# A change to a kernel

A Trainium2 kernel in raw Bass. Each change is traced through the code before it is run; then its result is given, and at the end why.

## The inputs

From the reference program:

~~~python
D_MODEL = 1024
BATCH = 1
SEQ = 512
DEPTH = 1
CHUNK = 64
MEM_LEN = 256
EPS = 1e-6
S5_WIDTH = D_MODEL // 2
S5_GROUP_DIM = 16
S5_GROUPS = S5_WIDTH // S5_GROUP_DIM
S5_STATE = 64
SGU_WIDTH = D_MODEL // 2
SGU_GROUPS = 4
SGU_GROUP_DIM = SGU_WIDTH // SGU_GROUPS
SGU_BLOCK = 2 * CHUNK
XA_HEADS = 4
XA_HEAD_DIM = 128
XA_WIDTH = XA_HEADS * XA_HEAD_DIM
N_BRANCHES = 3
D_FF = -(-8 * D_MODEL // (3 * 256)) * 256
SPLITS = (S5_WIDTH, S5_WIDTH + SGU_WIDTH, S5_WIDTH + 2 * SGU_WIDTH,
          S5_WIDTH + 2 * SGU_WIDTH + XA_WIDTH)
IN_WIDTH = S5_WIDTH + 2 * SGU_WIDTH + XA_WIDTH + N_BRANCHES * D_MODEL
kernel_name = "hybrid_s5_gmlp_memxattn_block"
~~~

The reference program's inputs, by name, type and shape:

~~~text
x: float32 [1, 512, 1024]
mem: float32 [1, 256, 1024]
g_mix: float32 [1, 1024]
w_in: float32 [1, 1024, 5120]
b_gate: float32 [1, 3072]
a_re: float32 [1, 32, 64]
a_im: float32 [1, 32, 64]
log_dt: float32 [1, 32]
bm_re: float32 [1, 32, 64, 16]
bm_im: float32 [1, 32, 64, 16]
cm_re: float32 [1, 32, 16, 64]
cm_im: float32 [1, 32, 16, 64]
d_skip: float32 [1, 512]
w_glu: float32 [1, 512, 512]
b_glu: float32 [1, 512]
g_sgu: float32 [1, 512]
beta_sgu: float32 [1, 512]
w_s: float32 [1, 4, 128, 128]
b_s: float32 [1, 4, 128]
g_mem: float32 [1, 1024]
w_kv: float32 [1, 1024, 1024]
w_a_out: float32 [1, 512, 1024]
w_b_out: float32 [1, 512, 1024]
w_c_out: float32 [1, 512, 1024]
w_out: float32 [1, 1024, 1024]
g_ffn: float32 [1, 1024]
w_gate: float32 [1, 1024, 2816]
w_up: float32 [1, 1024, 2816]
w_down: float32 [1, 2816, 1024]
g_final: float32 [1024]
~~~

## The kernel

This version passes the check below. Parts that the changes do not touch are left out, as marked.

~~~python
from contextlib import ExitStack
import concourse.bass as bass
import numpy as np
from concourse import mybir
P = 128
D = 1024
T = 512
M = 256
KD = D // P
WB = 512
KB = WB // P
FF = 2816
KF = FF // P
HEADS = 4
EPS = 1e-6
SCALE = 128.0 ** -0.5
TILE = 1024
# ... lines 18 to 30 left out
T_FF = T_WO + KD
T_DN = T_FF + 4 * (KF // 2)
TILES = T_DN + KF
WARM_UP = 10
RAW = 2
NS = 2
C_GMIX, C_GMEM, C_GFFN, C_GFIN = 0, 8, 16, 24
C_BGATE = 32
C_BGLU = C_BGATE + 24
C_ID = C_BGLU + 4
# ... lines 41 to 43 left out
C_BIM = C_BRE + 256
C_CRE = C_BIM + 256
C_CIM = C_CRE + 256
C_D = C_CIM + 256
N_SMALL = C_D + 16
TWO_PI = 2 * np.pi
ROUNDER = 12582912.0
PI_HI = 6.28125
PI_MID = float(np.float32(round((TWO_PI - PI_HI) * 2 ** 20) / 2 ** 20))
# ... lines 53 to 59 stand in the diff
    ALU = mybir.AluOpType
    AX = mybir.AxisListType.X
    ds = bass.ds
    with ExitStack() as ctx:
        def sem(name):
            return ctx.enter_context(nc.semaphore(name))
        base = (nc.sbuf_base + 63) // 64 * 64
        def at(name, off, shape, dt=F):
            return nc.alloc_sbuf_tensor_at(name, shape, dt, offset=off)
# ... lines 69 to 71 left out
        o_x = o_lo + NS * 4096
        o_h = o_x + 16384
        o_a = o_h + 32768
# ... lines 75 to 79 left out
        o_g = o_f + 8192
        o_uc = o_g + 6144
        o_s = o_uc + 8192
        o_d = o_s + (N_SMALL * 4 + 63) // 64 * 64
        raw = at("raw", o_raw, [P, RAW, TILE])
        w_hi = at("w_hi", o_hi, [P, NS, TILE], R)
        w_lo = at("w_lo", o_lo, [P, NS, TILE], R)
        xT = at("xT", o_x, [P, KD, T])
        bpow = [at(f"bpow{i}", o_x + 4096 * i, [P, L, BLOCKS, 16]) for i in range(2)]
# ... lines 89 to 97 stand in the diff
        memf = at("memf", o_a, [P, KD, M])
        qT = at("qT", o_a, [P, HEADS, T])
        kT = at("kT", o_a + 8192, [P, HEADS, M])
        vM = at("vM", o_a + 12288, [P, 2, WB])
        mgf = at("mgf", o_a, [P, KD, T])
        vtok = at("vtok", o_b, [P, 4, WB])
        mtok = at("mtok", o_b, [P, 2, D])
        ug = at("ug", o_b + 8192, [P, KB, T])
# ... lines 106 to 112 left out
        ca = [[at(f"ca{j}_{i}", o + 2560 * i, [P, ROUND, L + 1, CH]) for i in range(2)]
              for j, o in enumerate((o_b + 8192, o_u))]
# ... lines 115 to 133 left out
        act_hi = at("act_hi", o_a, [P, KF, T], R)
        act_lo = at("act_lo", o_a + KF * T * 4, [P, KF, T], R)
        assert o_a + 2 * KF * T * 4 == o_e
        xtok = at("xtok", o_e, [P, 4, D])
# ... lines 138 to 142 left out
        std = at("std", o_e + 10240, [P, T])
# ... lines 144 to 155 left out
        small = at("small", o_s, [P, N_SMALL])
        s5p = at("s5p", o_d, [P, 20, BLOCKS])
        o_d2 = o_d + 1280
        ones = at("ones", o_d2, [P, P])
        rstd = at("rstd", o_d2 + 512, [P, T])
        o_d3 = o_d2 + 2560
        (eps, hbias, tstd, trstd, mtstd, mtrstd, tssq) = (
            at(n, o_d3 + 128 * i, shape) for i, (n, shape) in enumerate((
                ("eps", [P, 1]), ("hbias", [P, 28]), ("tstd", [P, 4]), ("trstd", [P, 4]),
                ("mtstd", [P, 2]), ("mtrstd", [P, 2]), ("tssq", [P, 6]))))
        assert o_d3 + 128 * 7 <= nc.sbuf_usable_end, o_d3 + 128 * 7 - nc.sbuf_usable_end
        (stats, mv, vrs, vstd, smx, snm, ssum, srec) = (
            at(n, o_s + (4 * C_BRE + 63) // 64 * 64 + 128 * i, shape) for i, (n, shape) in enumerate((
                ("stats", [P, 4, 6]), ("mv", [P, 4, 2]), ("vrs", [P, 4]), ("vstd", [P, 4]),
                ("smx", [P, 16]), ("snm", [P, 16]), ("ssum", [P, 16]), ("srec", [P, 16]))))
        bank = [ctx.enter_context(nc.psum_tensor(f"bank{i}", [P, T], F)) for i in range(8)]
        ident = small[:, C_ID:C_ID + P]
        def fv(t):
            return t.bitcast(F)
        def flat(ap):
            return ap.rearrange("p a b -> p (a b)")
        def sems(names):
            return [sem(n) for n in names.split()]
        raw_loaded = [sem(f"raw_loaded{i}") for i in range(RAW)]
        first_loaded = [sem(f"first_loaded{i}") for i in range(4)]
        w_rounded, w_ready, w_half, first_rounded = sems("w_rounded w_ready w_half first_rounded")
        w_used = sem("w_used")
        x_loaded = [sem(f"x_loaded{i}") for i in range(4)]
        vec_loaded, small_loaded, mem_loaded, sgu_loaded, last_loaded = sems(
# ... lines 185 to 187 left out
        consts, wst_masked, warm_set, hbias_ready = sems("consts wst_masked warm_set hbias_ready")
        dve_step = sem("dve_step")
        norms = {n: dict(zip(("sq", "sum", "ssq", "std", "hi", "lo"),
                             sems(" ".join(f"{n}_{k}" for k in ("sq", "sum", "ssq", "std", "hi", "lo")))))
                 for n in ("x", "m", "f")}
        tok_sq, tok_std, diag_x, diag_m, wide_x, wide_m, rstd_ready, mrstd_ready = sems(
            "tok_sq tok_std diag_x diag_m wide_x wide_m rstd_ready mrstd_ready")
        za_taken, zv_taken, zq_taken, k_taken, v_taken, zu_scaled, zu_ready = sems(
            "za_taken zv_taken zq_taken k_taken v_taken zu_scaled zu_ready")
        var_ready, vstd_ready, vln_ready = sems("var_ready vstd_ready vln_ready")
        sgu_done, sgu_taken, yb_f, yb_hi_s, yb_lo_s = sems("sgu_done sgu_taken yb_f yb_hi_s yb_lo_s")
        sc_done, mx_ready, exp_done, p_ready = sems("sc_done mx_ready exp_done p_ready")
        pt_done, pt_act, pt_dve, pv_done, o_hi_s, o_lo_s = sems("pt_done pt_act pt_dve pv_done o_hi_s o_lo_s")
        dt_ready, ang_ready, trig_ready = sems("dt_ready ang_ready trig_ready")
        j1_g, j1_th, j1_merge = sems("j1_g j1_th j1_merge")
        uc_ready, pow_ready, pads_ready, ba_ready, ca_ready = sems("uc_ready pow_ready pads_ready ba_ready ca_ready")
        gt_done, gt_ready, toep_ready, vin_done, st_ready, y_done, y_taken = sems(
            "gt_done gt_ready toep_ready vin_done st_ready y_done y_taken")
        ya_hi_s, ya_lo_s, glu_th, y2_f, y2_hi_s, y2_lo_s = sems("ya_hi_s ya_lo_s glu_th y2_f y2_hi_s y2_lo_s")
# ... lines 207 to 220 stand in the diff
        SCORE_BANK, PT_BANK = (0, 2, 0, 0), (2, 2, 0, 2)
# ... lines 222 to 228 stand in the diff
                self.eng, self.s, self.base, self.n = eng, s, 0, 0
            def go(self, ins):
                ins.then_inc(self.s, 1)
                self.n += 1
            def wait(self):
                self.eng.wait_ge(self.s, self.base + self.n)
            def link(self, ins):
                self.go(ins)
                self.wait()
# ... lines 238 to 245 left out
        def _(sp):
            def load_weights(s, t, tile):
                sp.dma_start(raw[:, s, :], tile).then_inc(raw_loaded[s], 16)
            def load_x(i):
                sp.dma_start(xT[:, 2 * i:2 * i + 2, :], xt_d[:, 2 * i:2 * i + 2, :]).then_inc(x_loaded[i], 16)
            def load_first(t, j):
                c = slice(j * TILE // 2, (j + 1) * TILE // 2)
                sp.dma_start(raw[:, t, c], w_d[t, :, c]).then_inc(first_loaded[2 * t + j], 16)
            def next_weights(t):
                sp.wait_ge(w_ready, t + 1 - RAW)
                load_weights(t % RAW, t, w_d[t, :, :])
            sp.dma_start(small[:, 0:C_BRE], small_d[:, 0:C_BRE]).then_inc(vec_loaded, 16)
# ... lines 258 to 266 left out
            for t in range(4):
                sp.dma_start(xtok[:, t, :], xtok_d[:, t, :]).then_inc(xtok_loaded[t], 16)
            next_weights(3)
            sp.dma_start(small[:, C_BRE:N_SMALL], small_d[:, C_BRE:N_SMALL]).then_inc(small_loaded, 16)
            next_weights(4)
            sp.dma_start(memf[:, :, :], mem_d).then_inc(mem_loaded, 16)
            sp.dma_start(mtok[:, :, :], mtok_d).then_inc(mtok_loaded, 16)
            next_weights(5)
            sp.dma_start(sgu[:, :, :], sgu_d).then_inc(sgu_loaded, 16)
            for t in range(6, T_WO):
                next_weights(t)
                if t == T_J2 - 2:
                    sp.wait_ge(ba_ready, ROUNDS)
                    sp.wait_ge(ca_ready, ROUNDS)
                    for i in range(4):
                        load_x(i)
            with nc.sync.Fori(T_WO // RAW, TILES // RAW - 1) as i:
                for s in range(RAW):
                    sp.wait_ge(w_ready, i * RAW + (s + 1 - RAW))
                    load_weights(s, i * RAW + s, w_d[ds(i * RAW + s, 1), :, :].rearrange("a p n -> p (a n)"))
# ... lines 287 to 301 stand in the diff
            nc.gpsimd.memset(eps[:, :], EPS).then_inc(consts, 1)
            def low_weights(s, t, rounded=None):
                pool.wait_ge(w_rounded, t - 1 if rounded is None else rounded)
                nc.gpsimd.tensor_tensor(w_lo[:, s, :], raw[:, s, :], fv(w_hi[:, s, :]),
                                        ALU.subtract).then_inc(w_ready, 1)
            def low_half(s, j):
                c = slice(j * TILE // 2, (j + 1) * TILE // 2)
                return nc.gpsimd.tensor_tensor(w_lo[:, s, c], raw[:, s, c], fv(w_hi[:, s, c]), ALU.subtract)
            def low_weights_in_halves(s, t):
                pool.wait_ge(w_rounded, t - 1)
                for j, done in enumerate((w_half, w_ready)):
                    low_half(s, j).then_inc(done, 1)
            for t in range(NS):
                for j, done in enumerate((w_half, w_ready)):
# ... lines 316 to 321 left out
            nc.gpsimd.affine_select(out=wst, in_=wst, pattern=[[0, 4], [1, P]], compare_op=ALU.is_ge,
                                    fill=0.0, base=0, channel_multiplier=-1).then_inc(wst_masked, 1)
            for t in range(T_QK + 4, T_J1):
                low_weights_in_halves(t % NS, t)
            with nc.gpsimd.Fori(T_J1 // NS, TILES // NS - 1) as i:
                for s in range(NS):
                    low_weights(s, i * NS + s)
            pool.wait_ge(w_rounded, TILES - 3)
# ... lines 330 to 352 stand in the diff
                slot = t % NS
                act.wait_ge(raw_loaded[slot], 16 * (per // 2) * m + 16 * (t // 2))
                act.wait_ge(w_used, per * m + (t + 1 - NS))
                nc.scalar.activation(w_hi[:, slot, :], raw[:, slot, :], ACT.Copy).then_inc(w_rounded, 1)
            def round_first(t, j):
                c = slice(j * TILE // 2, (j + 1) * TILE // 2)
                act.wait_ge(first_loaded[2 * t + j], 16)
                nc.scalar.activation(w_hi[:, t, c], raw[:, t, c], ACT.Copy).then_inc(first_rounded, 1)
            def root(out, src):
                return nc.scalar.activation(out, src, ACT.Sqrt, bias=eps[:, 0:1], scale=1.0 / D)
            def round_tile(s, dst, src, gain, k):
                nc.scalar.activation(dst[:, k, :], src[:, k, :], ACT.Copy,
                                     scale=small[:, gain + k:gain + k + 1]).then_inc(s["hi"], 1)
            def round_x(i):
                act.wait_ge(x_loaded[i], 16)
                for k in (2 * i, 2 * i + 1):
                    round_tile(norms["x"], h_hi, xT, C_GMIX, k)
            def token_square(x, t, col):
                nc.scalar.activation(x[:, t, :], x[:, t, :], ACT.Square, accum_out=tssq[:, col:col + 1]
                                     ).then_inc(tok_sq, 1)
            act.wait_ge(consts, 1)
            nc.scalar.activation(tstd[:, 0:1], ones[:, 0:1], ACT.Exp)
            act.wait_ge(vec_loaded, 16)
            nc.scalar.activation(s5p[:, 0, :], small[:, C_LDT:C_LDT + 16], ACT.Exp).then_inc(dt_ready, 1)
# ... lines 377 to 395 left out
            root(tstd[:, :], tssq[:, 0:4]).then_inc(tok_std, 1)
            round_weights(T_ZV)
            act.wait_ge(mem_loaded, 16)
            for k in range(KD):
                round_tile(norms["m"], m_hi, memf, C_GMEM, k)
# ... lines 401 to 405 left out
            root(mtstd[:, :], tssq[:, 4:6]).then_inc(tok_std, 1)
            def chunked(q):
                for j in range(L):
                    src = uT[32 * q:32 * q + 32, :, :].rearrange("p m (c j) -> p m c j", j=L)
                    dst = uc[32 * j:32 * j + 32, :, :].rearrange("p (m q) c -> p m q c", q=ROUND)
                    nc.scalar.activation(dst[:, :, q, :], src[:, :, :, j], ACT.Copy).then_inc(uc_ready, 1)
# ... lines 412 to 419 left out
            act.wait_ge(w_used, T_ZV + 4)
            for c in range(4):
                nc.scalar.activation(vtok[:, c, :], bank[4 + c][:, :], ACT.Gelu_apprx_tanh,
                                     scale=trstd[:, c:c + 1]).then_inc(zv_taken, 1)
# ... lines 424 to 426 left out
            nc.scalar.activation(vstd[:, :], mv[:, :, 1], ACT.Sqrt, bias=eps[:, 0:1]).then_inc(vstd_ready, 1)
# ... lines 428 to 431 left out
            def softmax_exp(h):
                for tt in range(4):
# ... lines 434 to 438 left out
                    nc.scalar.activation(prob[:, i % 8, :], bank[b][:, (tt % 2) * M:(tt % 2 + 1) * M], ACT.Exp,
                                         bias=snm[:, i:i + 1], scale=SCALE, accum_out=ssum[:, i:i + 1]
# ... lines 441 to 444 left out
            def take_pt(h):
# ... lines 446 to 448 left out
                nc.scalar.activation(pT[:, h % 2, 0, :], bank[PT_BANK[h]][:, :], ACT.Copy).then_inc(pt_act, 1)
            def round_o(h):
                act.wait_ge(pv_done, h + 1)
                nc.scalar.activation(o_hiT[:, h, :], bank[4 + h % 2][:, :], ACT.Copy).then_inc(o_hi_s, 1)
            def round_yb(g):
                act.wait_ge(yb_f, g + 1)
                nc.scalar.activation(yb_hi[:, g, :], ug[:, g, :], ACT.Copy).then_inc(yb_hi_s, 1)
# ... lines 456 to 481 left out
            nc.scalar.mul(hbias[:, :], small[:, C_BGATE:C_BGATE + 28], 0.5).then_inc(hbias_ready, 1)
# ... lines 483 to 498 left out
            def spread_c(m):
                if m >= 2:
                    act.wait_ge(y_done, m - 1)
                for i, c0 in enumerate((C_CRE, C_CIM)):
                    for g in range(2):
                        pr, ch = slice(64 * g, 64 * g + 64), slice(16 * g, 16 * g + 16)
                        first = small[pr, c0:c0 + 256].rearrange("p (b h) -> p b h", h=16)[:, 4 * m:4 * m + 4, :]
# ... lines 506 to 543 left out
            def round_merged(g):
                act.wait_ge(j2_m, g + 1)
                nc.scalar.activation(mg_hi[:, g, :], mf[:, g % 2, :], ACT.Copy).then_inc(j2_hi, 1)
            def glu(t):
                act.wait_ge(w_used, T_GLU + t + 1)
# ... lines 549 to 552 left out
                for c in (2 * t, 2 * t + 1):
                    act.wait_ge(y2_f, c + 1)
                    nc.scalar.activation(y2_hi[:, c, :], y2f[:, c % 2, :], ACT.Copy).then_inc(y2_hi_s, 1)
# ... lines 556 to 562 left out
            for c in range(KB):
                nc.scalar.activation(ya_hi[:, c, :], yaf[:, c, :], ACT.Copy).then_inc(ya_hi_s, 1)
# ... lines 565 to 589 left out
            s = norms["f"]
            for k in range(KD):
                round_weights(T_WO + k + 2)
                act.wait_ge(x1_ready, k + 5)
                round_tile(s, h_hi, xT, C_GFFN, k)
                act.wait_ge(s["sum"], max(k, 1))
                nc.scalar.activation(sq[:, k % 2, :], xT[:, k, :], ACT.Square).then_inc(s["sq"], 1)
            round_weights(T_FF + 2)
            act.wait_ge(s["ssq"], 1)
            root(std[:, :], bank[4][:, :]).then_inc(s["std"], 1)
            with nc.scalar.Fori(0, KF // 2) as i:
                def round_hidden(n):
                    act.wait_ge(ff_act, 2 * i + (n + 1))
                    nc.scalar.activation(act_hi[:, ds(2 * i + n, 1), :], actf[:, n:n + 1, :], ACT.Copy
# ... lines 604 to 610 left out
                round_weights(T_FF + 5, i, 4)
                round_hidden(1)
                round_weights(T_FF + 6, i, 4)
            with nc.scalar.Fori(0, KF // 2 - 3) as i:
                for j in range(2):
                    round_weights(T_DN + 3 + j, i, 2)
            round_weights(T_DN + KF - 3)
            act.wait_ge(last_loaded, 16)
# ... lines 619 to 650 stand in the diff
            steps = Steps(dve, dve_step)
            go, link = steps.go, steps.link
            def tt(out, a, b, op):
                return V.tensor_tensor(out, a, b, op)
            def low_tile(s, hi, lo, src, gain, k):
                dve.wait_ge(s["hi"], k + 1)
                V.scalar_tensor_tensor(lo[:, k, :], src[:, k, :], small[:, gain + k:gain + k + 1], fv(hi[:, k, :]),
                                       ALU.mult, ALU.subtract).then_inc(s["lo"], 1)
# ... lines 659 to 661 left out
            are, aim = small[:, C_ARE:C_ARE + 16], small[:, C_AIM:C_AIM + 16]
# ... lines 663 to 667 left out
            link(tt(TH, aim, DT, ALU.mult))
            link(V.tensor_scalar(T0, TH, 1.0 / TWO_PI, ROUNDER, ALU.mult, ALU.add))
            link(V.tensor_scalar(T1, T0, ROUNDER, None, ALU.subtract))
            link(V.scalar_tensor_tensor(T0, T1, -PI_HI, TH, ALU.mult, ALU.add))
            link(V.scalar_tensor_tensor(T2, T1, -PI_MID, T0, ALU.mult, ALU.add))
            link(V.scalar_tensor_tensor(T0, T1, -PI_LO, T2, ALU.mult, ALU.add))
            link(V.tensor_scalar(RR, T0, SIN_MAX, -SIN_MAX, ALU.min, ALU.max))
            link(V.tensor_scalar(T1, RR, -1.0, None, ALU.mult))
            link(tt(T2, T1, RR, ALU.max))
            V.tensor_scalar(RC, T2, -1.0, HALF_PI, ALU.mult, ALU.add).then_inc(ang_ready, 1)
            for k in range(KD):
                if k % 2 == 0:
                    dve.wait_ge(x_loaded[k // 2], 16)
                low_tile(norms["x"], h_hi, h_lo, xT, C_GMIX, k)
# ... lines 682 to 687 left out
            go(V.tensor_scalar(T2, ARE, -1.0, None, ALU.add))
            link(tt(T3, T0, T1, ALU.add))
            link(V.reciprocal(T4, T3))
# ... lines 691 to 693 left out
            link(tt(T3, T0, T1, ALU.add))
            link(tt(FRE, T3, T4, ALU.mult))
# ... lines 696 to 698 left out
            link(tt(T3, T0, T1, ALU.subtract))
# ... lines 700 to 729 left out
            dve.wait_ge(w_used, 1)
# ... lines 731 to 740 left out
            V.tensor_copy(rstd[:, :], bank[7][:, :]).then_inc(rstd_ready, 1)
            dve.wait_ge(rstd_ready, 1)
            for c in range(KB):
                dve.wait_ge(w_used, T_ZA + c + 1)
                tt(uT[:, c, :], bank[c][:, :], rstd[:, :], ALU.mult).then_inc(za_taken, 1)
# ... lines 746 to 781 left out
            def take_qk(c):
                dve.wait_ge(w_used, T_QK + 2 * c + 1)
                tt(qT[:, c, :], bank[c][:, :], rstd[:, :], ALU.mult).then_inc(zq_taken, 1)
                dve.wait_ge(w_used, T_QK + 2 * c + 2)
                tt(kT[:, c, :], bank[4 + c][:, 0:M], mrstd[:, :], ALU.mult).then_inc(k_taken, 1)
            def normalize_v(c):
                link(V.scalar_tensor_tensor(vtok[:, c, :], vtok[:, c, :], mv[:, c, 0:1], sgu[:, 0, :],
                                            ALU.subtract, ALU.mult))
                V.scalar_tensor_tensor(vtok[:, c, :], vtok[:, c, :], vrs[:, c:c + 1], sgu[:, 1, :],
                                       ALU.mult, ALU.add).then_inc(vln_ready, 1)
# ... lines 792 to 829 left out
            def scale_u(c):
                dve.wait_ge(w_used, T_VU + 2 * c + 2)
                tt(ug[:, c, :], bank[6 + c % 2][:, :], rstd[:, :], ALU.mult).then_inc(zu_scaled, 1)
            def add_mix_bias(g):
# ... lines 834 to 837 left out
                bias = sgu[:, 2, g * P:(g + 1) * P].unsqueeze(1).to_broadcast([P, 4, P])
                tt(th[:, g % 2, :].rearrange("p (b t) -> p b t", b=4),
                   bank[b][:, :].rearrange("p (b t) -> p b t", b=4), bias, ALU.add).then_inc(sgu_taken, 1)
# ... lines 841 to 860 left out
            dve.wait_ge(w_used, T_VU + 7)
# ... lines 862 to 889 left out
            for m in range(ROUNDS):
                t0 = T_J1 + 6 * m
                blocks = slice(4 * m, 4 * m + 4)
                def scale_gate(n, idx):
                    dve.wait_ge(w_used, t0 + (0, 1, 3, 4)[idx] + 1)
                    dve.wait_ge(j1_merge, 4 * m + (0, 0, 1, 2)[idx])
                    tt(th[:, n, :], bank[n][:, :], rstd[:, :], ALU.mult).then_inc(j1_g, 1)
                def merge(first, n):
                    val = 4 * m + (0 if first else 2) + n + 1
                    dve.wait_ge(w_used, t0 + (3 if first else 6))
# ... lines 900 to 912 left out
                for i in range(2):
                    V.tensor_copy(flat(gt[i][:, :, :]), bank[4 + i][:, :]).then_inc(gt_ready, 1)
# ... lines 915 to 952 left out
                tt(st[1][:, :, 1:NC], q0, q2, ALU.add).then_inc(st_ready, 1)
# ... lines 954 to 956 left out
            def scale_gate0(g):
                dve.wait_ge(w_used, J2_TILE[g] + 1)
                if g >= 4:
                    dve.wait_ge(j2_prod, g - 3)
                tt(zg[:, g % 4, :], bank[G_BANK[g % 4]][:, :], rstd[:, :], ALU.mult).then_inc(j2_g, 1)
            def merge0(g):
                dve.wait_ge(w_used, J2_OUT[g // 2] + 1)
# ... lines 964 to 966 left out
                V.scalar_tensor_tensor(prod[:, :], zg[:, g % 4, :], 1.0, bank[Y_BANK[g % 4]][:, :],
                                       ALU.add, ALU.mult).then_inc(j2_prod, 1)
# ... lines 969 to 1004 left out
            s = norms["f"]
# ... lines 1006 to 1009 left out
            with nc.vector.Fori(0, 2) as i:
                for c in range(4):
                    dve.wait_ge(w_used, 4 * i + (T_WO + c + 1))
                    xi = xT[:, ds(4 * i + c, 1), :].rearrange("p a t -> p (a t)")
                    V.scalar_tensor_tensor(xi, bank[c][:, :], 0.5, xi, ALU.mult, ALU.add).then_inc(x1_ready, 1)
                    dve.wait_ge(x1_ready, 4 * i + (c + 5))
                    dve.wait_ge(s["hi"], 4 * i + (c + 1))
                    V.scalar_tensor_tensor(h_lo[:, ds(4 * i + c, 1), :].rearrange("p a t -> p (a t)"), xi,
                                           small[:, ds(4 * i + (C_GFFN + c), 1)],
                                           fv(h_hi[:, ds(4 * i + c, 1), :]).rearrange("p a t -> p (a t)"),
                                           ALU.mult, ALU.subtract).then_inc(s["lo"], 1)
                    dve.wait_ge(s["sq"], 4 * i + (c + 1))
                    dve.wait_ge(s["sum"], 4 * i + (c + 1))
                    tt(sqsum[:, :], sqsum[:, :], sq[:, c % 2, :], ALU.add).then_inc(s["sum"], 1)
                    dve.wait_ge(s["lo"], 4 * i + (c + 1))
            before(dve, ff_g, ff_u, ff_lo)
            dve.wait_ge(s["std"], 1)
            V.reciprocal(rstd[:, :], std[:, :]).then_inc(rstd_ready, 1)
            dve.wait_ge(rstd_ready, 2)
            with nc.vector.Fori(0, KF // 2) as i:
                for n in range(2):
                    dve.wait_ge(w_used, 4 * i + (T_FF + n + 1))
                    dve.wait_ge(ff_lo, 2 * i + 1)
                    tt(silu[:, n, :], bank[n][:, :], rstd[:, :], ALU.mult).then_inc(ff_g, 1)
                for n in range(2):
                    dve.wait_ge(w_used, 4 * i + (T_FF + n + 3))
                    tt(actf[:, n, :], bank[2 + n][:, :], rstd[:, :], ALU.mult).then_inc(ff_u, 1)
                    dve.wait_ge(ff_u, 2 * i + (n + 2))
                    dve.wait_ge(ff_silu, 2 * i + (n + 1))
                    tt(actf[:, n, :], actf[:, n, :], silu[:, n, :], ALU.mult).then_inc(ff_act, 1)
                for n in range(2):
# ... lines 1041 to 1086 stand in the diff
            def product(out, a, b, first, last):
                mm(out, a[0], b[0], start=first, stop=False)
                mm(out, a[0], b[1], start=False, stop=False)
                return mm(out, a[1], b[0], start=False, stop=last)
            def weight(slot, k, c0, n, width):
                lo = k * width + c0
                return w_hi[:, slot % NS, lo:lo + n], w_lo[:, slot % NS, lo:lo + n]
            def pair(hi, lo, k):
                return hi[:, k, :], lo[:, k, :]
            def column_tile(out, slot, x, kn, c0=0, width=P):
                for k in range(kn):
                    ins = product(out, weight(slot, k, c0, P, width), x(k), k == 0, k == kn - 1)
                return ins
            def tile_ready(t):
                pe.wait_ge(w_ready, t + 1)
            def h(k):
                return pair(h_hi, h_lo, k)
            def column_tile_in_halves(t, out, x):
                pe.wait_ge(w_half, t + 1)
                for k in range(KD):
                    if k == KD // 2:
                        tile_ready(t)
                    ins = product(out, weight(t, k, 0, P, P), x(k), k == 0, k == KD - 1)
                return ins
            def square_sum(s, b, width, count):
                pe.wait_ge(s["sum"], count)
                mm(bank[b][:, 0:width], ones[:, :], sqsum[:, 0:width], start=True, stop=True).then_inc(s["ssq"], 1)
            def wide_rows(b, diag, n, done):
                mm(bank[b][:, 0:n], ones[:, :], flat(diag), start=True, stop=True).then_inc(done, 1)
            def h_when_ready(k):
                pe.wait_ge(norms["x"]["lo"], k + 1)
                return h(k)
            pe.wait_ge(consts, 1)
            for i in range(WARM_UP):
                mm(bank[7][:, 0:P], ones[:, :], ones[:, :], start=True, stop=True)
            pe.wait_ge(warm_set, 1)
            for i in range(4):
                mm(bank[7][:, :], warm_r[:, 0:P], warm_r[:, :], start=True, stop=True)
            for i in range(4):
                mm(bank[7][:, :], warm_h[:, 0:P], warm_h[:, :], start=True, stop=True)
            for i in range(4):
                mm(bank[i][:, :], warm_r[:, 0:P], warm_r[:, :], start=True, stop=True)
            for j, ready in enumerate((w_half, w_ready)):
                for t in range(NS):
                    pe.wait_ge(ready, t + 1)
                    for k in range(4 * j, 4 * j + 4):
                        ins = product(bank[t][:, :], weight(t, k, 0, P, P), h_when_ready(k) if t == 0 else h(k),
                                      k == 0, k == KD - 1)
                    if j:
                        ins.then_inc(w_used, 1)
            for c in range(2, KB):
                column_tile_in_halves(T_ZA + c, bank[c][:, :], h).then_inc(w_used, 1)
            pe.wait_ge(diag_x, 1)
            wide_rows(7, xdiag[:, :, :], T, wide_x)
            for t in range(4):
# ... lines 1142 to 1155 left out
                ins.then_inc(w_used, 1)
            pe.wait_ge(norms["m"]["lo"], KD)
            pe.wait_ge(mrstd_ready, 1)
            for c in range(KB):
                pe.wait_ge(za_taken, c + 1)
                column_tile_in_halves(T_QK + 2 * c, bank[c][:, :], h).then_inc(w_used, 1)
                pe.wait_ge(zv_taken, c + 1)
                column_tile_in_halves(T_QK + 2 * c + 1, bank[4 + c][:, 0:M], lambda k: pair(m_hi, m_lo, k)
                                      ).then_inc(w_used, 1)
# ... lines 1165 to 1187 left out
            def value_weights(t):
# ... lines 1189 to 1197 left out
                ins.then_inc(w_used, 1)
            def zu(c):
                if c >= 2:
                    pe.wait_ge(zu_scaled, c - 1)
                column_tile_in_halves(T_VU + 2 * c + 1, bank[6 + c % 2][:, :], h).then_inc(w_used, 1)
# ... lines 1203 to 1282 left out
            for m in range(ROUNDS):
                t0 = T_J1 + 6 * m
                def gate(j, b, free):
# ... lines 1286 to 1288 left out
                    column_tile(bank[b][:, :], j, h, KD).then_inc(w_used, 1)
                def outs(j, hi, lo, ready, free):
# ... lines 1291 to 1296 left out
                    ins.then_inc(w_used, 1)
# ... lines 1298 to 1307 left out
            def gate0(g):
# ... lines 1309 to 1311 left out
                column_tile(bank[G_BANK[g % 4]][:, :], J2_TILE[g] % NS, h, KD).then_inc(w_used, 1)
            def out_a(q):
# ... lines 1314 to 1316 left out
                for n in range(2):
                    if q >= 2:
                        pe.wait_ge(j2_prod, 2 * (q - 2) + n + 1)
                    ins = column_tile(bank[Y_BANK[(2 * q + n) % 4]][:, :], t % NS, lambda k: pair(y2_hi, y2_lo, k), KB,
                                      n * P, 2 * P)
                ins.then_inc(w_used, 1)
# ... lines 1323 to 1330 left out
            for t in range(2):
                tile_ready(T_GLU + t)
                pe.wait_ge(ya_lo_s, KB)
                for n in range(2):
                    ins = column_tile(bank[Y_BANK[2 * t + n]][:, :], t, lambda k: pair(ya_hi, ya_lo, k), KB,
                                      n * P, 2 * P)
                ins.then_inc(w_used, 1)
# ... lines 1338 to 1345 left out
            with nc.tensor.Fori(0, 2) as i:
                def merged(k):
                    pe.wait_ge(j2_lo, k + 1)
                    return pair(mg_hi, mg_lo, k)
                for c in range(4):
                    pe.wait_ge(x1_ready, 4 * i + (c + 1))
                    pe.wait_ge(w_ready, 4 * i + (T_WO + c + 1))
                    column_tile(bank[c][:, :], c, merged if c == 0 else lambda k: pair(mg_hi, mg_lo, k), KD
                                ).then_inc(w_used, 1)
            def feed(i, g, free):
                for n in range(2):
                    pe.wait_ge(free, 2 * i + 1)
                    pe.wait_ge(w_ready, 4 * i + (T_FF + 2 * g + n + 1))
                    column_tile(bank[2 * g + n][:, :], n, h, KD).then_inc(w_used, 1)
            for n in range(2):
                tile_ready(T_FF + n)
                for k in range(KD):
                    pe.wait_ge(norms["f"]["lo"], k + 1)
                    ins = product(bank[n][:, :], weight(n, k, 0, P, P), h(k), k == 0, k == KD - 1)
# ... lines 1365 to 1439 stand in the diff
        part = w[:, c * P:(c + n) * P].reshape(-1, P, n * P)
        tiles.append(part.transpose(1, 0, 2).reshape(P, TILE))
    def rows(w, k, n=1):
        tiles.append(w[k * P:(k + n) * P].reshape(n, P, -1).transpose(1, 0, 2).reshape(P, TILE))
    za, zu, zv, zq, gates = np.split(w_in, [WB, 2 * WB, 3 * WB, 4 * WB], axis=1)
    for c in range(KB):
        columns(za, c)
    for k in range(0, KD, 2):
        rows(zv, k, 2)
# ... lines 1449 to 1451 left out
    for c in range(KB):
        rows(w_kv[:, WB:], 2 * c, 2)
# ... lines 1454 to 1470 left out
    for f in range(0, KF, 2):
# ... lines 1472 to 1474 left out
    for k in range(KF):
        rows(w_down, k)
    assert len(tiles) == TILES
    return np.stack(tiles)
def kernel(**inputs):
    import concourse.bacc as bacc
    from concourse.bass_utils import run_bass_kernel_spmd
    a = {k: np.asarray(v) for k, v in inputs.items()}
    def feature_major(x, n):
        return np.ascontiguousarray(x.reshape(n, KD, P).transpose(2, 1, 0))
    def token_major(x, n):
        return np.ascontiguousarray(x.reshape(n // P, P, D).transpose(1, 0, 2))
    def states(v):
        return v.reshape(BLOCKS, P).T
    def vector(v):
        return v.reshape(-1, P).T
    def b_rows(v):
        return v.reshape(BLOCKS, P, 16).transpose(1, 0, 2).reshape(P, 256)
    def c_rows(v):
        return b_rows(v.transpose(0, 2, 1))
    skip = np.tile(a["d_skip"][0].reshape(BLOCKS, CH).T, (L, 1))
    small = np.concatenate([
        vector(a["g_mix"][0]), vector(a["g_mem"][0]), vector(a["g_ffn"][0]), vector(a["g_final"]),
        vector(a["b_gate"][0]), vector(a["b_glu"][0]), np.eye(P, dtype=np.float32),
        states(a["a_re"][0]), states(a["a_im"][0]), states(np.broadcast_to(a["log_dt"][0][:, None], (32, 64))),
        b_rows(a["bm_re"][0]), b_rows(a["bm_im"][0]), c_rows(a["cm_re"][0]), c_rows(a["cm_im"][0]),
        skip], axis=1)
    wide = [np.broadcast_to(v.reshape(1, WB), (P, WB)) for v in (a["g_sgu"][0], a["beta_sgu"][0], a["b_s"][0])]
    mix = a["w_s"][0].transpose(2, 0, 1).reshape(P, WB)
    arrays = {
        "xt_dram": feature_major(a["x"], T),
        "xtok_dram": token_major(a["x"], T),
        "mem_dram": feature_major(a["mem"], M),
# ... lines 1508 to 1520 stand in the diff
~~~

## The check

Each version is built for the chip and then run in the instruction-level simulator with its race detector on. The run must end, and the outputs must be finite and agree with the reference within bounds. A version can fail by a data race, a semaphore race, a deadlock, NaN or inf, wrong values, a read of memory that it has not written, or a refusal by the build. The simulator fills memory that was never written with NaN and refuses most reads of bytes that still belong to an earlier tile.

## Change 1, to the kernel above

~~~diff
--- before.py
+++ after.py
@@ -53,7 +53,7 @@
 PI_LO = float(np.float32(TWO_PI - PI_HI - PI_MID))
 HALF_PI = float(np.float32(np.pi / 2))
 SIN_MAX = 3.1415925
-def build(nc, xt_d, xtok_d, mem_d, mtok_d, small_d, sgu_d, w_d, out_d):
+def build(nc, xt_d, xtok_d, mem_d, mtok_d, small_d, sgu_d, row_d, w_d, out_d):
     F = mybir.dt.float32
     R = mybir.dt.float32r
     ACT = mybir.ActivationFunctionType
@@ -89,9 +89,12 @@
         cpow = [at(f"cpow{i}", o_x + 8192 + 4096 * i, [P, L, BLOCKS, 16]) for i in range(2)]
         h_hi = at("h_hi", o_h, [P, KD, T], R)
         h_lo = at("h_lo", o_h + 16384, [P, KD, T], R)
-        osq = at("osq", o_h, [P, KD, T])
-        osum = at("osum", o_h + 16384, [P, 2, T])
-        spread = at("spread", o_h + 20480, [P, 4, P])
+        g_row = at("g_row", o_h + 4096, [P, D])
+        squares = at("squares", o_h + 8192, [P, 2, T])
+        x2g = at("x2g", o_h + 12288, [P, T])
+        (ssq0, ssq1, obias, ostd, orec) = (
+            at(n, o_h + 14336 + 128 * i, [P, 4]) for i, n in enumerate(("ssq0", "ssq1", "obias", "ostd", "orec")))
+        y_out = at("y_out", o_x, [P, 4, D])
         last_raw = at("last_raw", o_h, [P, TILE])
         last_hi = at("last_hi", o_h + 22528, [P, TILE], R)
         last_lo = at("last_lo", o_h + 26624, [P, TILE], R)
@@ -207,14 +210,9 @@
         j2_g, j2_th, j2_prod, j2_m, j2_hi, j2_lo = sems("j2_g j2_th j2_prod j2_m j2_hi j2_lo")
         x1_ready = sem("x1_ready")
         ff_g, ff_u, ff_silu, ff_act, ff_hi, ff_lo = sems("ff_g ff_u ff_silu ff_act ff_hi ff_lo")
-        dn_part, part_taken = sems("dn_part part_taken")
-        dn_done, x2_ready, x2_sq, sum_dve, sum_pool, xg_ready = sems(
-            "dn_done x2_ready x2_sq sum_dve sum_pool xg_ready")
-        o_ssq, o_std, diag_ready, o_wide, o_rstd = sems("o_ssq o_std diag_ready o_wide o_rstd")
-        out_dve, out_pool, out_stored = sems("out_dve out_pool out_stored")
-        OUT_DVE, OUT_POOL = range(0, 6), range(6, KD)
-        HALF = T // 2
-        HALVES = (slice(0, HALF), slice(HALF, T))
+        x1_turned, dn_done, o_sq, o_bias, o_std, o_rec, x2g_ready = sems(
+            "x1_turned dn_done o_sq o_bias o_std o_rec x2g_ready")
+        row_loaded, out_dve, out_act, out_stored = sems("row_loaded out_dve out_act out_stored")
         def before(eng, *sems):
             for x in sems:
                 eng.drain().then_inc(x, 1)
@@ -222,7 +220,6 @@
         SGU_BANK = (6, 7, 0, 1)
         J2_TILE = [T_J2 + t for t in (0, 1, 2, 3, 6, 7, 10, 11)]
         J2_OUT = [T_J2 + t for t in (8, 9, 12, 13)]
-        WIDE_BANKS = ((1, 2), (3, 4))
         Y_BANK, G_BANK = (2, 3, 6, 7), (0, 1, 4, 5)
         class Steps:
             def __init__(self, eng, s):
@@ -287,15 +284,16 @@
             next_weights(TILES - 2)
             sp.wait_ge(w_used, T_DN)
             sp.dma_start(last_raw[:, :], w_d[TILES - 1, :, :]).then_inc(last_loaded, 16)
-            for h, tokens in enumerate(HALVES):
-                for k in (0, 2, 6, 4):
-                    if k in OUT_DVE:
-                        sp.wait_ge(out_dve, len(OUT_DVE) * h + k + 2)
+            sp.dma_start(g_row[:, :], row_d).then_inc(row_loaded, 16)
+            for t in range(4):
+                for n in range(2):
+                    if t == 3 and n == 1:
+                        sp.wait_ge(out_act, 1)
                     else:
-                        sp.wait_ge(out_pool, len(OUT_POOL) * h + k - OUT_POOL[0] + 2)
-                    sp.dma_start(out_d[k:k + 2, :, tokens].rearrange("k p t -> p k t"), xT[:, k:k + 2, tokens]
-                                 ).then_inc(out_stored, 16)
-            sp.wait_ge(out_stored, 16 * KD)
+                        sp.wait_ge(out_dve, 2 * t + n + 1)
+                    cols = slice(n * T, (n + 1) * T)
+                    sp.dma_start(out_d[t, :, cols], y_out[:, t, cols]).then_inc(out_stored, 16)
+            sp.wait_ge(out_stored, 16 * 8)
         @block.gpsimd
         def _(pool):
             nc.gpsimd.memset(ones[:, :], 1.0)
@@ -330,23 +328,6 @@
             nc.gpsimd.tensor_tensor(last_lo[:, :], last_raw[:, :], fv(last_hi[:, :]), ALU.subtract
                                     ).then_inc(w_ready, 1)
             low_weights(0, TILES - 2, TILES - 2)
-            def sum_odd(h, tokens):
-                pool.wait_ge(x2_sq, KD * h + 4)
-                nc.gpsimd.tensor_tensor(osum[:, 1, tokens], osq[:, 1, tokens], osq[:, 3, tokens], ALU.add
-                                        ).then_inc(sum_pool, 1)
-                pool.wait_ge(x2_sq, KD * h + 6)
-                pool.wait_ge(sum_pool, 2 * h + 1)
-                nc.gpsimd.tensor_tensor(osum[:, 1, tokens], osum[:, 1, tokens], osq[:, 5, tokens], ALU.add
-                                        ).then_inc(sum_pool, 1)
-            def scale_out(h, tokens):
-                pool.wait_ge(o_rstd, h + 1)
-                for k in OUT_POOL:
-                    pool.wait_ge(xg_ready, len(OUT_POOL) * h + k - OUT_POOL[0] + 1)
-                    nc.gpsimd.tensor_tensor(xT[:, k, tokens], xT[:, k, tokens], rstd[:, tokens], ALU.mult
-                                            ).then_inc(out_pool, 1)
-            for step in (sum_odd, scale_out):
-                for h, tokens in enumerate(HALVES):
-                    step(h, tokens)
         @block.scalar
         def _(act):
             def round_weights(t, m=0, per=0):
@@ -619,32 +600,20 @@
             nc.scalar.activation(last_hi[:, :], last_raw[:, :], ACT.Copy).then_inc(w_rounded, 1)
             round_weights(T_DN + KF - 2)
             nc.scalar.activation(tstd[:, :], trstd[:, :], ACT.Sqrt)
-            def square_x2(h, k):
-                act.wait_ge(x2_ready, KD * h + k + 1)
-                nc.scalar.activation(osq[:, k, HALVES[h]], xT[:, k, HALVES[h]], ACT.Square).then_inc(x2_sq, 1)
-            def times_gain(h):
-                for k in OUT_POOL:
-                    act.wait_ge(x2_sq, KD * h + k + 1)
-                    nc.scalar.activation(xT[:, k, HALVES[h]], xT[:, k, HALVES[h]], ACT.Copy,
-                                         scale=small[:, C_GFIN + k:C_GFIN + k + 1]).then_inc(xg_ready, 1)
-            def last_root(h):
-                act.wait_ge(o_ssq, h + 1)
-                root(tstd[:, 2 * h:2 * h + 2], bank[0][:, 0:2]).then_inc(o_std, 1)
-            def take_wide(h):
-                act.wait_ge(o_wide, 2 * h + 2)
-                nc.scalar.activation(rstd[:, HALVES[h]], bank[WIDE_BANKS[h][1]][:, 0:HALF], ACT.Copy
-                                     ).then_inc(o_rstd, 1)
-            for k in range(KD):
-                square_x2(0, k)
-            times_gain(0)
-            for k in range(KD):
-                square_x2(1, k)
-                if k == 3:
-                    last_root(0)
-            times_gain(1)
-            take_wide(0)
-            last_root(1)
-            take_wide(1)
+            for t in range(4):
+                for n, ssq in enumerate((ssq0, ssq1)):
+                    act.wait_ge(dn_done, 2 * t + n + 1)
+                    if t:
+                        act.wait_ge(o_sq, 2 * t + n - 1)
+                    nc.scalar.activation(squares[:, n, :], bank[2 * t + n][:, :], ACT.Square,
+                                         accum_out=ssq[:, t:t + 1]).then_inc(o_sq, 1)
+                act.wait_ge(o_sq, 2 * t + 2)
+                act.wait_ge(o_bias, t + 1)
+                nc.scalar.activation(ostd[:, t:t + 1], ssq1[:, t:t + 1], ACT.Sqrt, bias=obias[:, t:t + 1],
+                                     scale=1.0 / D).then_inc(o_std, 1)
+            act.wait_ge(x2g_ready, 1)
+            act.wait_ge(o_rec, 4)
+            nc.scalar.activation(y_out[:, 3, T:D], x2g[:, :], ACT.Copy, scale=orec[:, 3:4]).then_inc(out_act, 1)
         @block.vector
         def _(dve):
             V = nc.vector
@@ -1041,46 +1010,20 @@
                     dve.wait_ge(ff_hi, 2 * i + (n + 1))
                     tt(act_lo[:, ds(2 * i + n, 1), :], actf[:, n:n + 1, :], fv(act_hi[:, ds(2 * i + n, 1), :]),
                        ALU.subtract).then_inc(ff_lo, 1)
-            def add_x1(h, k):
-                tokens = HALVES[h]
-                dve.wait_ge(dn_done, KD * h + k + 1)
-                tt(xT[:, k, tokens], bank[k][:, tokens], xT[:, k, tokens], ALU.add).then_inc(x2_ready, 1)
-                if k in (3, 5, 7):
-                    dve.wait_ge(x2_sq, KD * h + k)
-                    if k > 3:
-                        dve.wait_ge(sum_dve, 3 * h + k // 2 - 1)
-                    tt(osum[:, 0, tokens], osq[:, 0, tokens] if k == 3 else osum[:, 0, tokens],
-                       osq[:, k - 1, tokens], ALU.add).then_inc(sum_dve, 1)
-            def spread_root(h):
-                dve.wait_ge(o_std, h + 1)
-                c = slice(2 * h, 2 * h + 2)
-                link(V.reciprocal(trstd[:, c], tstd[:, c]))
-                tt(spread[:, c, :], ident.unsqueeze(1).to_broadcast([P, 2, P]),
-                   trstd[:, c].unsqueeze(2).to_broadcast([P, 2, P]), ALU.mult).then_inc(diag_ready, 1)
-            def scale_out(h, tiles):
-                dve.wait_ge(o_wide, 2 * h + 1)
-                for k in tiles:
-                    V.scalar_tensor_tensor(xT[:, k, HALVES[h]], xT[:, k, HALVES[h]],
-                                           small[:, C_GFIN + k:C_GFIN + k + 1], bank[WIDE_BANKS[h][0]][:, 0:HALF],
+            dve.wait_ge(row_loaded, 16)
+            for t in range(4):
+                dve.wait_ge(o_sq, 2 * t + 1)
+                V.tensor_scalar(obias[:, t:t + 1], ssq0[:, t:t + 1], 1.0 / D, EPS, ALU.mult, ALU.add).then_inc(o_bias, 1)
+                if t == 3:
+                    dve.wait_ge(o_sq, 8)
+                    tt(x2g[:, :], bank[7][:, :], g_row[:, T:D], ALU.mult).then_inc(x2g_ready, 1)
+                dve.wait_ge(o_std, t + 1)
+                V.reciprocal(orec[:, t:t + 1], ostd[:, t:t + 1]).then_inc(o_rec, 1)
+                dve.wait_ge(o_rec, t + 1)
+                for n in range(1 if t == 3 else 2):
+                    cols = slice(n * T, (n + 1) * T)
+                    V.scalar_tensor_tensor(y_out[:, t, cols], bank[2 * t + n][:, :], orec[:, t:t + 1], g_row[:, cols],
                                            ALU.mult, ALU.mult).then_inc(out_dve, 1)
-            for k in range(KD):
-                if k < KD - 1:
-                    dve.wait_ge(dn_part, k + 1)
-                else:
-                    dve.wait_ge(w_used, T_DN + KF - 2)
-                tt(xT[:, k, :], bank[k][:, :], xT[:, k, :], ALU.add).then_inc(part_taken, 1)
-            dve.wait_ge(part_taken, KD)
-            for k in range(KD):
-                add_x1(0, k)
-            for k in range(KD):
-                if k == 4:
-                    spread_root(0)
-                add_x1(1, k)
-            dve.wait_ge(x2_ready, 2 * KD)
-            scale_out(0, OUT_DVE[:4])
-            spread_root(1)
-            scale_out(0, OUT_DVE[4:])
-            scale_out(1, OUT_DVE)
         @block.tensor
         def _(pe):
             mm = nc.tensor.matmul
@@ -1365,75 +1308,51 @@
                 ins.then_inc(w_used, 1)
             square_sum(norms["f"], 4, T, KD + 1)
             feed(0, 1, ff_u)
+            def turn_x1(t):
+                for n in range(2):
+                    for j in range(4):
+                        ins = mm(bank[2 * t + n][:, j * P:(j + 1) * P], xT[:, 4 * n + j, t * P:(t + 1) * P], ident,
+                                 start=j == 0, stop=False)
+                ins.then_inc(x1_turned, 1)
+            pe.wait_ge(norms["f"]["std"], 1)
+            turn_x1(2)
+            turn_x1(3)
             with nc.tensor.Fori(1, KF // 2) as i:
                 feed(i, 0, ff_g)
                 feed(i, 1, ff_u)
-            def down(slot, n, x, first, last):
-                return product(bank[n][:, :], weight(slot, 0, n * P, P, 0), x, first, last)
+            def down(hi, lo, w, t, n, last=False):
+                o = bank[2 * t + n][:, :]
+                cols, rows = slice(n * T, (n + 1) * T), slice(t * P, (t + 1) * P)
+                mm(o, hi[:, rows], w[0][:, cols], start=False, stop=False)
+                mm(o, hi[:, rows], w[1][:, cols], start=False, stop=False)
+                return mm(o, lo[:, rows], w[0][:, cols], start=False, stop=last)
+            def slot_weights(s):
+                return w_hi[:, s, :], w_lo[:, s, :]
             for k in range(2):
                 tile_ready(T_DN + k)
-                for n in (4, 5, 6, 7, 0, 1, 2, 3):
-                    if k == 0 and n == 0:
+                for t in (2, 3, 0, 1):
+                    if k == 0 and t == 0:
                         pe.wait_ge(ff_g, KF + 1)
                         pe.wait_ge(ff_u, KF + 1)
+                        turn_x1(0)
+                        turn_x1(1)
                     pe.wait_ge(ff_lo, k + 2)
-                    ins = down(k, n, pair(act_hi, act_lo, k), k == 0, False)
+                    for n in range(2):
+                        ins = down(act_hi[:, k, :], act_lo[:, k, :], slot_weights(k), t, n)
                 ins.then_inc(w_used, 1)
             pe.wait_ge(ff_lo, KF - 1)
-            with nc.tensor.Fori(1, KF // 2 - 2) as i:
-                for j in range(2):
-                    pe.wait_ge(w_ready, 2 * i + (T_DN + j + 1))
-                    x = [a[:, ds(2 * i + j, 1), :].rearrange("p a t -> p (a t)") for a in (act_hi, act_lo)]
-                    for n in range(KD):
-                        ins = down(j, n, x, False, False)
-                    ins.then_inc(w_used, 1)
-            for k in (KF - 4, KF - 3):
+            for k in range(2, KF - 2):
                 tile_ready(T_DN + k)
-                for n in range(KD):
-                    ins = down(k, n, pair(act_hi, act_lo, k), False, k == KF - 3)
-                    if k == KF - 3 and n < KD - 1:
-                        ins.then_inc(dn_part, 1)
+                for t in range(4):
+                    for n in range(2):
+                        ins = down(act_hi[:, k, :], act_lo[:, k, :], slot_weights(k % 2), t, n)
                 ins.then_inc(w_used, 1)
-            def last_products(h, n):
-                cols = slice(n * P, (n + 1) * P)
-                weights = ((w_hi[:, 0, cols], w_lo[:, 0, cols]), (last_hi[:, cols], last_lo[:, cols]))
-                for k, w in zip((KF - 2, KF - 1), weights):
-                    x = act_hi[:, k, HALVES[h]], act_lo[:, k, HALVES[h]]
-                    ins = product(bank[n][:, HALVES[h]], w, x, k == KF - 2, k == KF - 1)
-                ins.then_inc(dn_done, 1)
-            def last_sum(h):
-                pe.wait_ge(sum_dve, 3 * h + 3)
-                pe.wait_ge(sum_pool, 2 * h + 2)
-                pe.wait_ge(x2_sq, KD * h + KD)
-                sums = (osum[:, 0, HALVES[h]], osum[:, 1, HALVES[h]], osq[:, KD - 1, HALVES[h]])
-                for t in range(HALF // P):
-                    for i, x in enumerate(sums):
-                        ins = mm(bank[0][:, t:t + 1], x[:, t * P:(t + 1) * P], ones[:, 0:1],
-                                 start=i == 0, stop=i == len(sums) - 1)
-                ins.then_inc(o_ssq, 1)
-            def widen(h):
-                pe.wait_ge(diag_ready, h + 1)
-                for b in WIDE_BANKS[h]:
-                    mm(bank[b][:, 0:HALF], ones[:, :], flat(spread[:, 2 * h:2 * h + 2, :]), start=True, stop=True
-                       ).then_inc(o_wide, 1)
             pe.wait_ge(ff_lo, KF + 1)
             tile_ready(TILES - 1)
-            for n in range(KD):
-                pe.wait_ge(part_taken, n + 1)
-                last_products(0, n)
-            for n in range(KD):
-                pe.wait_ge(x2_ready, n + 1)
-                last_products(1, n)
-                if n == 3:
-                    pe.wait_ge(x2_ready, KD + 1)
-                    last_sum(0)
-                if n == 6:
-                    pe.wait_ge(x2_ready, KD + 3)
-                    widen(0)
-            pe.wait_ge(o_std, 1)
-            last_sum(1)
-            pe.wait_ge(x2_ready, KD + 5)
-            widen(1)
+            for t in range(4):
+                for n in range(2):
+                    down(act_hi[:, KF - 2, :], act_lo[:, KF - 2, :], slot_weights(0), t, n)
+                    down(act_hi[:, KF - 1, :], act_lo[:, KF - 1, :], (last_hi, last_lo), t, n, True).then_inc(dn_done, 1)
 def _stream(w_in, w_kv, w_glu, w_a, w_b, w_c, w_out, w_gate, w_up, w_down):
     tiles = []
     def columns(w, c, n=1):
@@ -1508,13 +1427,14 @@
         "mtok_dram": token_major(a["mem"], M),
         "small_dram": np.ascontiguousarray(small),
         "sgu_dram": np.ascontiguousarray(np.stack([*wide, mix], axis=1)),
+        "row_dram": np.ascontiguousarray(np.broadcast_to(a["g_final"].reshape(1, D), (P, D))),
         "w_dram": _stream(*(a[k][0] for k in ("w_in", "w_kv", "w_glu", "w_a_out", "w_b_out", "w_c_out", "w_out",
                                               "w_gate", "w_up", "w_down"))),
     }
     nc = bacc.Bacc("TRN2", target_bir_lowering=False, num_devices=1)
     args = [nc.dram_tensor(n, x.shape, mybir.dt.from_np(x.dtype), kind="ExternalInput").ap()
             for n, x in arrays.items()]
-    out = nc.dram_tensor("out_dram", (KD, P, T), mybir.dt.float32, kind="ExternalOutput").ap()
+    out = nc.dram_tensor("out_dram", (T // P, P, D), mybir.dt.float32, kind="ExternalOutput").ap()
     build(nc, *args, out)
     r = run_bass_kernel_spmd(nc, [arrays], core_ids=[0])
-    return r.results[0]["out_dram"].reshape(D, T).T.reshape(1, T, D)
+    return r.results[0]["out_dram"].reshape(1, T, D)
~~~

### Trace

1. The diff, in order.
   - `build` gains `row_d`.
   - The o_h overlays `osq`, `osum`, `spread` become `g_row`, `squares`, `x2g` and five [P,4] columns; `y_out` covers `xT` at o_x.
   - The tail's semaphores are replaced; `HALVES` and `WIDE_BANKS` go.
   - SP loads `g_row` and stores eight [P,512] pieces; Pool's tail goes.
   - ACT squares the banks and takes roots; DVE makes `obias`, `orec`, `x2g`, `y_out`.
   - PE turns x1 into the banks and runs the down projection token-major.
   - Host: `row_dram` is added and the output is (4,128,1024).

2. Host arguments. The dict order is sgu, row, w, and `build` takes `sgu_d, row_d, w_d`, then `out_d`, so they match. `row_dram` is [128,1024], the shape of `g_row`. Output piece t, partition p is token 128t+p, so `reshape(1, T, D)` is right.

3. Bytes from o_h. `last_raw` 0..4096, `g_row` 4096..8192, `squares` 8192..12288 (2·512·4), `x2g` 12288..14336, the columns 14336..14976 (ends of 128-byte slots). `last_hi` is 22528..26624 and `last_lo`, from 26624, is one 4096-byte tile. Nothing overlaps. `y_out` is 4·1024·4 = 16384 bytes, exactly `xT`. No total grows.

4. Can the `g_row` DMA overwrite `h_hi` while it is read? SP has already passed `sp.wait_ge(w_used, T_DN)`, which counts PE's completion of all gate and up tiles, the last users of h. DVE's reads of `h_hi` made `h_lo`, whose `lo` count PE awaited before its first feed-forward products. ACT's writes precede those reads. `squares`, the columns and `x2g` are first written after `dn_done`, later still. Closed.

5. `turn_x1` arithmetic. The Trainium skill gives a matmul as `lhsT.T @ rhs`. The stationary operand is `xT[:, 4n+j, 128t:128t+128]`, [feature, token]; the moving operand is `ident`. The output is [token, feature] in columns 128j of bank 2t+n, hence features 512n+128j. For t=0,n=0,j=0 that is features 0..127; t=2,n=1,j=1 is block 5 in bank 5, columns 128..255; t=3,n=1,j=3 is block 7 in bank 7, columns 384..511. Both operands are fp32 in SBUF, and `ident` lies below C_BRE, outside the small overlays placed from `4 * C_BRE`.

6. Do `start=j == 0` and `stop=False` keep all four blocks? The PSUM page of the Trainium skill says the first flag clears the written bits of the whole 2 KiB bank; later matmuls overwrite where the bit is clear and add where it is set. j=0 clears and writes columns 0..127; j=1..3 find clear bits and overwrite; all 512 columns are then marked. The down products with `start=False` add onto x1. No later start hits that bank: the feed loop starts groups only in banks 0..3, while banks 4..7 hold x1. Closed for banks 4..7.

7. Are banks 4..7 free when `turn_x1(2)` starts? Bank 4 held the sum of squares, read by `root(std[:, :], bank[4][:, :])`; PE waits `norms["f"]["std"]` ≥ 1, incremented by that root. For DVE readers, `before(dve, ff_g, ff_u, ff_lo)` increments by drains, and `feed(0, 1, ff_u)` has waited ff_u ≥ 1, so all earlier DVE work, including the x1 updates of `xT`, is finished. ACT's own earlier reads of banks 5..7 precede the std root on its strict FIFO queue and fed DVE products that are already drained; some of those lines are left out. Does the std wait form a cycle? The root needs `ssq`, incremented by `square_sum` ahead of `feed(0, 1, ff_u)` on PE, and nothing from after the wait. No cycle.

8. Banks 0..3. `turn_x1(0)` and `turn_x1(1)` run at k=0, t=0 after ff_g and ff_u ≥ KF+1 = 23. Each has one drain plus 22 increments, so 23 means the last DVE read of banks 0..3 is complete. In order (2,3,0,1), t=0 is reached before t=1, so both are turned before any down product there. Closed.

9. Down products. `rows(w_down, k)` lays a tile as [FF row, 1024 outputs]; `act_hi[:, k, rows]` is [FF, 128 tokens]; the output is [token, 512], one full bank. Three terms hi·hi, hi·lo, lo·hi are as in `product`. Readiness: k=0 waits ff_lo ≥ 2, k=1 ≥ 3; `ff_lo, KF - 1` = 21 covers k up to 19 (1+20); `KF + 1` = 23 covers 20 and 21. Each act_lo increment follows its act_hi.

10. Weight counters. w_used gets 2 + 18 = 20 = KF-2 increments in this phase. The removed code gave 2 + 16 (a loop over i=1..8, two each) + 2 = 20, the same. Slot k%2 matches: k=2 slot 0, k=19 slot 1, k=20 slot 0. ACT's `round_weights(T_DN + KF - 2)` waits w_used T_DN+19, so slot 0 of k=18 is done. Pool increments w_ready for `last_lo`, then for tile TILES-2; `tile_ready(TILES - 1)` demands both. The last product uses `last_hi, last_lo`. Closed.

11. ACT loop. dn_done is 2t+n+1: 1,2 at t=0; 8 at the end. `squares[:, n]` is rewritten after o_sq ≥ 2t+n-1: t=1,n=0 waits 1, its previous writer; t=3,n=1 waits 6, the writer at t=2,n=1. The root reads `ssq1` after o_sq ≥ 2t+2 and `obias` after o_bias ≥ t+1. Value: ssq1/D + (ssq0/D + EPS), the full mean square. The accumulated columns differ per t, so DVE reading column t never meets ACT writing column t+1.

12. Could ACT and DVE meet on a PSUM bank, which the Trainium skill calls an error even for two reads? DVE reads bank 2t+n after o_std ≥ t+1, issued after both squares of t were awaited. Meanwhile ACT is on banks 2t+2 and later. At t=3 DVE reads bank 7 after o_sq ≥ 8, ACT's last PSUM read. PE finished each bank before its dn_done, and the remaining PE writes are to other banks. Closed.

13. DVE order and deadlock. For t: o_sq 2t+1, o_bias, o_std t+1, reciprocal, o_rec t+1, scaling. ACT's root t needs o_bias t+1, given before DVE waits on that root. At t=3 DVE gives o_bias 4 first, then waits o_sq 8, which does not need x2g. The same-engine read of `orec` has its semaphore wait. Each multiply has one PSUM tensor and one SBUF tensor, legal for VectorE. `row_loaded` precedes all.

14. Does `y_out` overwrite `xT` early? The first `y_out` write follows o_std 1, hence dn_done 2. PE's last read of `xT` is `turn_x1(1)` at k=0, far ahead; the Trainium skill states that matmuls complete in program order. ACT's write of `y_out[:, 3, T:D]` waits x2g_ready and o_rec 4, is disjoint from DVE's, and gives bank7·gain·rstd.

15. Stores. out_dve reaches 2+2+2+1 = 7; SP waits 1..7 and then out_act 1. Eight DMAs total 128 = `16 * 8`. `x1_turned` is never waited on, which is harmless. Whether a left-out line still names a removed symbol cannot be seen; all printed uses went with their definitions.

16. Weighing. The riskiest new access is `turn_x1(2)` and `turn_x1(3)` opening banks 4..7 during the feed phase; `pe.wait_ge(norms["f"]["std"], 1)` together with the drain behind ff_u closes it. The `y_out` overlay closes through dn_done. No fault was found; the forecast is that the version passes.

Verdict before the run: it passes the check (chance of passing: 88 in 100).

### Result

The version passed the check. It also gave the right result on a Trainium2 chip.

## Why change 1 passed

A near version failed with a data race:

~~~text
PsumBankConflict: PSUM bank conflict (core 0): Activation READ(bank7) and the earlier DVE READ(bank7) both use PSUM bank 7, partitions 0-31, and nothing orders them: the earlier instruction is DVE instruction #602 and engine Activation is only synchronized with DVE instructions through #597.
Prior Instruction I-2288 : DVE TensorTensor wait:S[dn_done]>=8 out=[dt.float32@x2g_61_set:[[512, 128], [1, 512]]] in=[dt.float32@bank7_set:[[512, 128], [1, 512]], dt.float32@g_row_59_set+512:[[1024, 128], [1, 512]]] op=AluOpType.mult  update:S[x2g_ready]++1
[cut]
~~~

From that version to this one:

~~~diff
--- before.py
+++ after.py
@@ -1016,5 +1016,5 @@
                 V.tensor_scalar(obias[:, t:t + 1], ssq0[:, t:t + 1], 1.0 / D, EPS, ALU.mult, ALU.add).then_inc(o_bias, 1)
                 if t == 3:
-                    dve.wait_ge(dn_done, 8)
+                    dve.wait_ge(o_sq, 8)
                     tt(x2g[:, :], bank[7][:, :], g_row[:, T:D], ALU.mult).then_inc(x2g_ready, 1)
                 dve.wait_ge(o_std, t + 1)
~~~

The place most easily broken is bank 7 at t = 3, which ACT and DVE both read. ACT takes `squares[:, n, :]` from `bank[2 * t + n]`; with t = 3, n = 1 that is bank 7, the eighth increment of `o_sq`. DVE makes `x2g` from bank 7 before waiting for the last root, so `o_std` does not yet order it. The line that does is `dve.wait_ge(o_sq, 8)`.

The near version waited `dn_done` ≥ 8 there. That proves PE has finished bank 7, but the same count releases ACT's square, so both engines may read at once. Its message names the DVE TensorTensor with `wait:S[dn_done]>=8` into `x2g` and an Activation READ(bank7). The Activation instruction itself is cut; likely it is the t = 3, n = 1 square, the only ACT read of bank 7 printed in this tail.

The deciding rule is on the skill's PSUM page and in the message: two engines must not access one bank and quadrant together, reads against reads included. The page says such a collision raises an error and mostly gives readers wrong data; no chip run of the near version is shown.

The other DVE reads of banks 0 to 6 follow `o_std` ≥ t + 1, given after both squares of that t.

The trace in hindsight. The forecast was right. Step 12 decided it: it asked whether ACT and DVE could meet on a bank even for two reads, and closed bank 7 with `o_sq` ≥ 8, the line the near version lacked. Recounted: `w_used` gains 2 + 18 = 20, `ff_lo` ends at 1 + 22 = 23, eight stores give 128, and the columns end at 14336 + 640 = 14976. Step 16 ranked `turn_x1(2)` as riskiest; the near run shows bank 7 as the tight place. Step 7 rested partly on left-out lines for ACT's earlier reads of banks 5 to 7, and step 15 on left-out lines for removed names; the pass settles both for the simulator and build, and the chip gave the right result.

To carry over. When a tail has ACT and DVE read the same PSUM bank, check that the second reader is ordered behind the first, as by a wait on a semaphore incremented by the first reader's instruction (here `o_sq`) or by a later compute instruction of its engine (here `o_std`); a wait on the matmul that filled the bank orders neither reader against the other.
